# Stage two: score units recut to span far and near keys; stage three: indexer loads, their semaphores and issuing queue rearranged

A Trainium2 kernel in raw Bass, reviewed for correctness before it was run.

## The reference

~~~python
import math
import jax
import jax.numpy as jnp
from jax import lax
import numpy as np
D_MODEL = 1024
BATCH = 1
SEQ = 4096
DEPTH = 1
DEC_BATCH = 8
DEC_SEQ = 16
PAST_LEN = 1024
CHUNK = 64
HEAD_DIM = 64
H_A = 8
KVH_A = 2
G_A = H_A // KVH_A
WINDOW = 128
WIN_CHUNKS = WINDOW // CHUNK
H_B = 8
KVH_B = 2
G_B = H_B // KVH_B
H_IDX = 4
D_IDX = 64
TOPK_MAX = 256
Q_BLOCK = 128
N_BUCKETS = 32
MAX_DIST = 128
H_TOT = H_A + H_B
D_A = H_A * HEAD_DIM
D_B = H_B * HEAD_DIM
D_MIX = D_A + D_B
EPS = 1e-6
SPLIT_SIZES = (D_A, KVH_A * HEAD_DIM, KVH_A * HEAD_DIM, D_A,
               D_B, KVH_B * HEAD_DIM, KVH_B * HEAD_DIM, D_B,
               H_IDX * D_IDX, D_IDX, H_IDX)
N_IN = sum(SPLIT_SIZES)
SPLIT_POINTS = tuple(int(c) for c in np.cumsum(SPLIT_SIZES)[:-1])
kernel_name = 'hybrid_stream_swa_sink_dsa_step'
def rms_norm(x, g):
    xf = x.astype(jnp.float32)
    y = xf * lax.rsqrt(jnp.mean(xf * xf, axis=-1, keepdims=True) + EPS)
    return (y * g.astype(jnp.float32)).astype(x.dtype)
def rel_bucket(rel):
    nb = N_BUCKETS // 2
    max_exact = nb // 2
    side = jnp.where(rel > 0, nb, 0)
    n = jnp.abs(rel)
    nf = jnp.maximum(n, 1).astype(jnp.float32)
    large = max_exact + (jnp.log(nf / max_exact) / math.log(MAX_DIST / max_exact)
                         * (nb - max_exact)).astype(jnp.int32)
    large = jnp.minimum(large, nb - 1)
    return side + jnp.where(n < max_exact, n, large)
def project(x, norm_g, w_in, qn_a, kn_a, qn_b, kn_b):
    b, t, _ = x.shape
    h = rms_norm(x, norm_g)
    p = h @ w_in
    qa, ka, va, ga, qb, kb, vb, gb, qi, ki, wi = jnp.split(p, SPLIT_POINTS, axis=-1)
    qa = rms_norm(qa.reshape(b, t, KVH_A, G_A, HEAD_DIM), qn_a)
    ka = rms_norm(ka.reshape(b, t, KVH_A, HEAD_DIM), kn_a)
    va = va.reshape(b, t, KVH_A, HEAD_DIM)
    qb = rms_norm(qb.reshape(b, t, KVH_B, G_B, HEAD_DIM), qn_b)
    kb = rms_norm(kb.reshape(b, t, KVH_B, HEAD_DIM), kn_b)
    vb = vb.reshape(b, t, KVH_B, HEAD_DIM)
    qi = qi.reshape(b, t, H_IDX, D_IDX)
    return qa, ka, va, ga, qb, kb, vb, gb, qi, ki, wi
def sink_attention(q, k, v, bias, mask, sink):
    s = jnp.einsum('...qhgd,...khd->...hgqk', q, k).astype(jnp.float32) * (HEAD_DIM ** -0.5)
    s = s + bias.astype(jnp.float32).transpose(2, 0, 1).reshape(KVH_A, G_A, bias.shape[0], bias.shape[1])
    s = jnp.where(mask, s, -jnp.inf)
    sk = sink.astype(jnp.float32).reshape(KVH_A, G_A, 1, 1)
    m = jnp.maximum(jnp.max(s, axis=-1, keepdims=True), sk)
    p = jnp.exp(s - m)
    w = p / (jnp.sum(p, axis=-1, keepdims=True) + jnp.exp(sk - m))
    return jnp.einsum('...hgqk,...khd->...qhgd', w.astype(v.dtype), v)
def swa_prompt(q, k, v, sink, rel_bias):
    b, t = q.shape[:2]
    n_c = t // CHUNK
    pad = WIN_CHUNKS * CHUNK
    band = pad + CHUNK
    kc = jnp.pad(k, ((0, 0), (pad, 0), (0, 0), (0, 0))).reshape(b, n_c + WIN_CHUNKS, CHUNK, KVH_A, HEAD_DIM)
    vc = jnp.pad(v, ((0, 0), (pad, 0), (0, 0), (0, 0))).reshape(b, n_c + WIN_CHUNKS, CHUNK, KVH_A, HEAD_DIM)
    kband = jnp.concatenate([kc[:, j:j + n_c] for j in range(WIN_CHUNKS + 1)], axis=2)
    vband = jnp.concatenate([vc[:, j:j + n_c] for j in range(WIN_CHUNKS + 1)], axis=2)
    qc = q.reshape(b, n_c, CHUNK, KVH_A, G_A, HEAD_DIM)
    rel = jnp.arange(band)[None, :] - pad - jnp.arange(CHUNK)[:, None]
    bias = rel_bias[rel_bucket(rel)][..., :H_A]
    key_pos = jnp.arange(n_c)[:, None] * CHUNK + jnp.arange(band)[None, :] - pad
    mask = (key_pos >= 0)[None, :, None, None, None, :]
    o = sink_attention(qc, kband, vband, bias, mask, sink)
    w_keep = min(WINDOW, t)
    return o.reshape(b, t, D_A), k[:, t - w_keep:], v[:, t - w_keep:]
def swa_step(q, k, v, ck, cv, sink, rel_bias):
    b, ds = q.shape[:2]
    w = ck.shape[1]
    kk = jnp.concatenate([ck, k], axis=1)
    vv = jnp.concatenate([cv, v], axis=1)
    rel = jnp.arange(w + ds)[None, :] - w - jnp.arange(ds)[:, None]
    bias = rel_bias[rel_bucket(rel)][..., :H_A]
    o = sink_attention(q, kk, vv, bias, True, sink)
    return o.reshape(b, ds, D_A), kk[:, ds:], vv[:, ds:]
def dsa_attend(q, qi, wi, k_all, v_all, ki_all, t_pos, topk, rel_bias):
    bsz, l_keys = k_all.shape[:2]
    q_chunk = t_pos // CHUNK
    adm = (jnp.arange(l_keys) // CHUNK)[None, None, :] <= q_chunk[None, :, None]
    r = jax.nn.relu(jnp.einsum('bqhe,ble->bqhl', qi, ki_all).astype(jnp.float32))
    score = jnp.einsum('bqhl,bqh->bql', r, wi.astype(jnp.float32))
    score = jnp.where(adm, score, -jnp.inf)
    _, idx = lax.top_k(score, topk)
    valid = (idx // CHUNK) <= q_chunk[None, :, None]
    bi = jnp.arange(bsz)[:, None, None]
    kg = k_all[bi, idx]
    vg = v_all[bi, idx]
    s = jnp.einsum('bqhgd,bqkhd->bqhgk', q, kg).astype(jnp.float32) * (HEAD_DIM ** -0.5)
    bias = rel_bias[rel_bucket(idx - t_pos[None, :, None])][..., H_A:].astype(jnp.float32)
    bias = bias.reshape(idx.shape[0], idx.shape[1], idx.shape[2], KVH_B, G_B).transpose(0, 1, 3, 4, 2)
    s = jnp.where(valid[:, :, None, None, :], s + bias, -jnp.inf)
    w = jax.nn.softmax(s, axis=-1)
    return jnp.einsum('bqhgk,bqkhd->bqhgd', w.astype(v_all.dtype), vg)
def dsa_prompt(q, k, v, qi, ki, wi, rel_bias):
    b, t = q.shape[:2]
    topk = min(TOPK_MAX, t // 4)
    n_qb = t // Q_BLOCK
    def to_blocks(a):
        return jnp.moveaxis(a.reshape((b, n_qb, Q_BLOCK) + a.shape[2:]), 1, 0)
    def block(args):
        qb, qib, wib, t0 = args
        t_pos = t0 + jnp.arange(Q_BLOCK)
        return dsa_attend(qb, qib, wib, k, v, ki, t_pos, topk, rel_bias)
    o = lax.map(block, (to_blocks(q), to_blocks(qi), to_blocks(wi), jnp.arange(n_qb) * Q_BLOCK))
    return jnp.moveaxis(o, 0, 1).reshape(b, t, D_B)
def dsa_step(q, k, v, qi, ki, wi, ck, cv, cki, rel_bias):
    b, ds = q.shape[:2]
    past = ck.shape[1]
    kk = jnp.concatenate([ck, k], axis=1)
    vv = jnp.concatenate([cv, v], axis=1)
    kki = jnp.concatenate([cki, ki], axis=1)
    topk = min(TOPK_MAX, (past + ds) // 4)
    t_pos = past + jnp.arange(ds)
    o = dsa_attend(q, qi, wi, kk, vv, kki, t_pos, topk, rel_bias)
    return o.reshape(b, ds, D_B)
def merge(oa, ga, ob, gb, w_out):
    y = jnp.concatenate([oa * jax.nn.silu(ga), ob * jax.nn.silu(gb)], axis=-1)
    return y @ w_out
def setup_inputs(seed: int = 0) -> dict:
    key = jax.random.key(seed)
    ks = jax.random.split(key, 16)
    f = jnp.float32
    w_win = min(WINDOW, PAST_LEN)
    return {
        'x_prompt': jax.random.normal(ks[0], (BATCH, SEQ, D_MODEL), f),
        'x_sample': jax.random.normal(ks[1], (DEC_BATCH, DEC_SEQ, D_MODEL), f),
        'cache_a_k': jax.random.normal(ks[2], (DEPTH, DEC_BATCH, w_win, KVH_A, HEAD_DIM), f),
        'cache_a_v': jax.random.normal(ks[3], (DEPTH, DEC_BATCH, w_win, KVH_A, HEAD_DIM), f),
        'cache_b_k': jax.random.normal(ks[4], (DEPTH, DEC_BATCH, PAST_LEN, KVH_B, HEAD_DIM), f),
        'cache_b_v': jax.random.normal(ks[5], (DEPTH, DEC_BATCH, PAST_LEN, KVH_B, HEAD_DIM), f),
        'cache_b_kidx': jax.random.normal(ks[6], (DEPTH, DEC_BATCH, PAST_LEN, D_IDX), f),
        'norm_g': 1.0 + 0.02 * jax.random.normal(ks[7], (DEPTH, D_MODEL), f),
        'w_in': jax.random.normal(ks[8], (DEPTH, D_MODEL, N_IN), f) * D_MODEL ** -0.5,
        'q_norm_a': 1.0 + 0.02 * jax.random.normal(ks[9], (DEPTH, HEAD_DIM), f),
        'k_norm_a': 1.0 + 0.02 * jax.random.normal(ks[10], (DEPTH, HEAD_DIM), f),
        'q_norm_b': 1.0 + 0.02 * jax.random.normal(ks[11], (DEPTH, HEAD_DIM), f),
        'k_norm_b': 1.0 + 0.02 * jax.random.normal(ks[12], (DEPTH, HEAD_DIM), f),
        'sink_a': 0.5 * jax.random.normal(ks[13], (DEPTH, H_A), f),
        'rel_bias': 0.5 * jax.random.normal(ks[14], (N_BUCKETS, H_TOT), f),
        'w_out': jax.random.normal(ks[15], (DEPTH, D_MIX, D_MODEL), f) * D_MIX ** -0.5,
    }
def reference(x_prompt, x_sample, cache_a_k, cache_a_v, cache_b_k, cache_b_v, cache_b_kidx,
              norm_g, w_in, q_norm_a, k_norm_a, q_norm_b, k_norm_b, sink_a, rel_bias, w_out):
    xp, xs = x_prompt, x_sample
    pa_k, pa_v, pb_k, pb_v, pb_ki = [], [], [], [], []
    sa_k, sa_v, sb_k, sb_v, sb_ki = [], [], [], [], []
    for l in range(DEPTH):
        lw = (norm_g[l], w_in[l], q_norm_a[l], k_norm_a[l], q_norm_b[l], k_norm_b[l])
        qa, ka, va, ga, qb, kb, vb, gb, qi, ki, wi = project(xp, *lw)
        oa, ka_keep, va_keep = swa_prompt(qa, ka, va, sink_a[l], rel_bias)
        ob = dsa_prompt(qb, kb, vb, qi, ki, wi, rel_bias)
        xp = xp + merge(oa, ga, ob, gb, w_out[l])
        pa_k.append(ka_keep)
        pa_v.append(va_keep)
        pb_k.append(kb)
        pb_v.append(vb)
        pb_ki.append(ki)
        qa, ka, va, ga, qb, kb, vb, gb, qi, ki, wi = project(xs, *lw)
        oa, ka_buf, va_buf = swa_step(qa, ka, va, cache_a_k[l], cache_a_v[l], sink_a[l], rel_bias)
        ob = dsa_step(qb, kb, vb, qi, ki, wi, cache_b_k[l], cache_b_v[l], cache_b_kidx[l], rel_bias)
        xs = xs + merge(oa, ga, ob, gb, w_out[l])
        sa_k.append(ka_buf)
        sa_v.append(va_buf)
        sb_k.append(kb)
        sb_v.append(vb)
        sb_ki.append(ki)
    return (xp, xs,
            jnp.stack(pa_k), jnp.stack(pa_v), jnp.stack(pb_k), jnp.stack(pb_v), jnp.stack(pb_ki),
            jnp.stack(sa_k), jnp.stack(sa_v), jnp.stack(sb_k), jnp.stack(sb_v), jnp.stack(sb_ki))
_drawn_inputs = setup_inputs
def setup_inputs(seed=0):
    import zlib
    import numpy as np
    out = dict(_drawn_inputs(seed))
    spreads = {}
    factors = {'norm_g': 2.834, 'q_norm_a': 8.0, 'q_norm_b': 8.0, 'k_norm_b': 3.133, 'sink_a': 64.0}
    for name, (base, spread) in spreads.items():
        noise = np.random.default_rng([zlib.crc32(name.encode()), seed]).standard_normal(out[name].shape)
        drawn = base * np.exp(spread * noise) if base else spread * noise
        out[name] = jnp.asarray(drawn.astype(out[name].dtype))
    for name, factor in factors.items():
        out[name] = (out[name] * factor).astype(out[name].dtype)
    return out
~~~

## The kernel before

This version passed the check below.

Parts that the change does not touch are left out, as marked.

~~~python
from contextlib import ExitStack
import numpy as np
import concourse.bass as bass
from concourse import mybir
F32 = mybir.dt.float32
F32R = mybir.dt.float32r
BF16 = mybir.dt.bfloat16
I32 = mybir.dt.int32
ALU = mybir.AluOpType
ACT = mybir.ActivationFunctionType
AX = mybir.AxisListType
P = 128
D_MODEL = 1024
KC = D_MODEL // P
SEQ = 4096
BATCHES = 8
DEC = 16
PAST = 1024
CHUNK = 64
HD = 64
HEADS = 8
KVH = 2
GROUP = HEADS // KVH
IDX_HEADS = 4
WINDOW = 128
TOPK = 256
BUCKETS = 32
EPS = 1e-6
N_IN = 2884
TILES = SEQ // P
SAMPLE = TILES
STEP = 512
NEAR = 2 * P
NEG = -1e30
PAD = -3e38
FAR_MAX = SEQ
WIDE = FAR_MAX + NEAR
T_COLS = 10 * P
RAMP = 384
QA, KA, VA, GA = 0, 512, 640, 768
QB, KB, VB, GB = 1280, 1792, 1920, 2048
QI, KI, WI = 2560, 2816, 2880
HALF = 768
PQI, PKI, PWI = 1536, 1792, 1856
CLASSES = [(2 + 4 * c, min(6 + 4 * c, TILES), c + 1) for c in range(8)]
# ... lines 46 to 63 left out
def build(nc, x_prompt, x_sample, cache_a_k, cache_a_v, cache_b_k, cache_b_v, cache_b_kidx,
# ... lines 65 to 68 left out
    def scratch(name, shape, dt=F32):
        return nc.dram_tensor(name, shape, dt, kind="Internal").ap()
# ... lines 71 to 86 left out
GROUPS = ("kv", "qa", "qb", "idx", "ga", "gb")
COLS = {"qa": (0, 512), "qb": (512, 1024), "kv": (1024, 1536), "idx": (1536, 1860), "ga": (1860, 2372), "gb": (2372, 2884)}
PK, PV, PQI, PKI = 1024, 1280, 1536, 2048
N_PROJ = 2176
SLOTS = 12
BIG = float(2 ** 100)
TESTS = 32
# ... lines 94 to 103 left out
PIECE = {p: n for n, p in enumerate(pieces_in_order())}
# ... lines 105 to 109 left out
SCORED = {}
for _u in range(2, TILES + 1):
    SCORED[_u] = sum(IDX_HEADS * len(units(v)) for v in range(2, _u))
LATER = 10
LATER_FROM = 23
# ... lines 115 to 124 left out
PROJ = {}
# ... lines 126 to 146 left out
STEP_US = [step_us(_t) for _t in range(TILES + 12)]
STEP_START = [sum(STEP_US[:_t]) for _t in range(TILES + 12)]
def us_at(t, slot):
    return STEP_START[t] + STEP_US[t] * slot / SLOTS
def search_times(first, load, extra):
    times, ends, clock, n = {}, {}, 0.0, 0
    waiting = sorted(extra)
# ... lines 154 to 171 left out
ACT_AT, ACT_END = search_times(2, act_us, [])
DVE_AT, DVE_END = search_times(3, dve_us, [(ACT_END[a] + 1.0, close_us(a)) for a in ACT_END])
FOUND_AT, MASK_AT = {}, {}
# ... lines 175 to 180 left out
FAR_AWAY = 1e9
# ... lines 182 to 188 left out
def stage_one(nc, x_prompt, x_sample, norm_g, w_in, q_norm_a, k_norm_a, q_norm_b, k_norm_b,
# ... lines 190 to 192 left out
    with ExitStack() as ctx:
        def sb(name, shape, dt=F32):
            return ctx.enter_context(nc.sbuf_tensor(name, shape, dt))
        def sem(name):
            return ctx.enter_context(nc.semaphore(name))
# ... lines 198 to 232 left out
        bank = ctx.enter_context(nc.psum_tensor("bank", [P, 8 * STEP], F32))
# ... lines 234 to 271 left out
        xt = nc.dram_tensor("x_transposed", (LATER, P, D_MODEL), F32, kind="Internal").ap()
# ... lines 273 to 276 left out
        def _(sp):
            ringed = [0]
            sp.dma_start(ident[:, :], eye).then_inc(s_const, 16)
            sp.dma_start(x[0][:, :], x_prompt[0, 0:P]).then_inc(s_x[0], 16)
            sp.dma_start(wg[:, :], norm_g.rearrange("l (c p) -> p (l c)", p=P),
                         allow_slow_non_contiguous=True).then_inc(s_const, 16)
            src = w_in[0].rearrange("(c p) n -> c p n", p=P)
            for i in range(4):
# ... lines 285 to 303 left out
                if i == 0:
                    for a, (qg, kg) in enumerate(((q_norm_a, k_norm_a), (q_norm_b, k_norm_b))):
                        for v in range(KVH):
                            sp.dma_start(q_gain[v * HD:(v + 1) * HD, a:a + 1], qg.rearrange("l d -> d l"),
                                         allow_slow_non_contiguous=True).then_inc(s_const, 16)
                        sp.dma_start(k_gain[:, a, :, :], bass.AP(kg.tensor, 0, [[0, P], [0, KVH], [1, HD]])).then_inc(s_const, 16)
                    sp.dma_start(x[1][:, :], x_prompt[0, P:2 * P]).then_inc(s_x[1], 16)
            def from_ring(dst, rows=P, cols=STEP):
                n = ringed[0] % 2
                ringed[0] += 1
                sp.dma_start(dst, ring[n][0:rows, 0:cols]).then_inc(s_ring[n], 16)
            def store_q(a, t):
                sp.wait_ge(s_tc, PIECE["qb" if a else "qa", t] + 1)
                from_ring(qk_t[t, :, a * STEP:(a + 1) * STEP])
            def store_chosen(t):
                c, k = divmod(t - 2, 4)
                far, near = (c + 1) * STEP, (t - 1) * P
                sp.wait_ge(s_mask, t - 1)
                sp.dma_start(chosen[t, :, 0:near], mask[:, 0:near]).then_inc(s_ch, 16)
                sp.dma_start(chosen[t, :, far:far + NEAR], mask[:, near:near + NEAR]).then_inc(s_ch, 16)
            stored = [2]
            def chosen_until(us):
# ... lines 326 to 329 left out
            for t in range(TILES + 2):
# ... lines 331 to 343 left out
                if t <= TILES:
# ... lines 345 to 347 left out
                    if t < TILES:
                        sp.dma_start(b_v_prompt[0, 0].rearrange("t h d -> t (h d)")[rows], proj[:, PV + P:PV + 2 * P]).then_inc(s_kv, 16)
                    else:
                        sp.dma_start(b_v_sample[0].rearrange("b t h d -> (b t) (h d)"), proj[:, PV + P:PV + 2 * P]).then_inc(s_kv, 16)
# ... lines 352 to 358 left out
                if t < TILES:
                    sp.dma_start(b_kidx_prompt[0, 0][rows], proj[:, PKI:PKI + HD]).then_inc(s_ki, 16)
                else:
                    sp.dma_start(b_kidx_sample[0].rearrange("b t d -> (b t) d"), proj[:, PKI:PKI + HD]).then_inc(s_ki, 16)
# ... lines 363 to 376 left out
                if t < TILES:
                    sp.dma_start(b_k_prompt[0, 0].rearrange("t h d -> t (h d)")[rows], proj[:, PK + P:PK + 2 * P]).then_inc(s_kv, 16)
                else:
                    sp.dma_start(b_k_sample[0].rearrange("b t h d -> (b t) (h d)"), proj[:, PK + P:PK + 2 * P]).then_inc(s_kv, 16)
# ... lines 381 to 393 left out
                if t == TILES:
                    sp.dma_start(a_k_sample[0, :, WINDOW - DEC:].rearrange("b t h d -> b t (h d)"), proj[:, PK:PK + P]).then_inc(s_last, 16)
                    sp.dma_start(a_v_sample[0, :, WINDOW - DEC:].rearrange("b t h d -> b t (h d)"), proj[:, PV:PV + P]).then_inc(s_last, 16)
                    sp.dma_start(wi_new, weight[:, t % 2, :]).then_inc(s_last, 16)
            chosen_until(FAR_AWAY)
            for i in range(2):
# ... lines 400 to 405 left out
        def _(pe):
# ... lines 407 to 435 left out
            def transpose_indexer(t):
# ... lines 437 to 441 left out
                to = piece_bank("ik", t)
                pe.transpose(to[:, 0:P], proj[:, PKI:PKI + P], ident[:, :]).then_inc(s_tp, 1)
            def project(name, t, later):
                n = PROJ[name, t]
# ... lines 446 to 458 left out
                ins.then_inc(s_pg, 1)
            def score_units(u, slot):
                for j, (c, n) in enumerate(units(u)):
                    if unit_slot(u, j) != slot:
# ... lines 463 to 495 left out
        def _(act):
# ... lines 497 to 522 left out
            def evacuate(name, t):
# ... lines 524 to 544 left out
                if name == "idx":
                    scale = row_scale[:, t:t + 1]
                    act.activation(weight[:, t % 2, :], p_bank[n % 2][:, 320:324], f, scale=scale).then_inc(s_wi, 1)
                    five = p_bank[n % 2][:, 0:320].rearrange("p (h d) -> p h d", d=HD).unsqueeze(2).to_broadcast([P, 5, 2, HD])
                    act.activation(proj[:, PQI:N_PROJ].rearrange("p (h o d) -> p h o d", o=2, d=HD), five, f, scale=scale).then_inc(s_ev, 1)
# ... lines 550 to 692 left out
        def _(pool):
# ... lines 694 to 721 left out
            def add_scores(u, slot):
                last = len(units(u)) - 1
                for j, (c, n) in enumerate(units(u)):
# ... lines 725 to 741 left out
                    if j == last:
                        pool.wait_ge(s_pa, SCORED[u] + IDX_HEADS * (last + 1))
                        width = (u + 1) * P
                        pool.memset(row_of(u)[0:CHUNK, width - CHUNK:width], PAD).then_inc(s_sum, 1)
            scale_row(0)
            for t in range(TILES + 1):
# ... lines 748 to 755 left out
        def _(dve):
# ... lines 757 to 764 left out
            def sum_heads(t):
# ... lines 766 to 772 left out
                dve.wait_ge(s_dve, tick.n)
                dve.nop(nofuse=True).then_inc(s_hs, 1)
            def split_q(t):
                dve.wait_ge(s_tc, PIECE["iq", t] + 1)
# ... lines 777 to 781 left out
            def choose(a, known):
# ... lines 783 to 795 left out
                dve.wait_ge(s_dve, n)
                dve.nop(nofuse=True).then_inc(s_fin, 1)
                tick(dve.scalar_tensor_tensor(to, tie, BIG, to, ALU.mult, ALU.add))
                dve.wait_ge(s_dve, tick.n)
                dve.nop(nofuse=True).then_inc(s_mask, 1)
            def choose_act(a):
                row = row_of(a)
# ... lines 803 to 815 left out
                dve.wait_ge(s_dve, tick.n)
                dve.nop(nofuse=True).then_inc(s_taken, 1)
                choose(a, value)
            def background():
# ... lines 820 to 871 left out
CHOICE_STEPS = 31 * 3 + 20
def top_keys(nc, dve, step, score, picks, ties, bits, stat, weights, s_cand, s_cnt, act_share):
# ... lines 874 to 877 left out
    for i in range(31):
        step(dve.memset(weights[:, i:i + 1], float(1 << (30 - i))))
    def choose(width, start, picks_free):
        cols = act_share(width)
        mine = width - cols
# ... lines 883 to 919 left out
        step(dve.scalar_tensor_tensor(junk, row, left, junk, ALU.is_le, ALU.mult))
        step(dve.tensor_tensor(picks[:, 0:width], picks[:, 0:width], junk, ALU.add))
        return dve.tensor_scalar(picks[:, 0:width], picks[:, 0:width], 1.0, -NEG, ALU.subtract, ALU.mult)
    return choose
ROW = SEQ
A_WIDE = 2 * P
def a_keys(t):
    return P if t == 0 else A_WIDE
def near_of(t):
    return min(NEAR, (t + 1) * P)
def n_steps(n):
    t, k = divmod(n, 6)
    return 2 if k < 2 else -(-(t + 1) // 4)
def n_blocks(n, g):
    t, k = divmod(n, 6)
    return a_keys(t) // P if k < 2 else min(4, t + 1 - 4 * g)
def score_units(n):
    t, k = divmod(n, 6)
    if k < 2:
        return [(0, 0, GROUP * a_keys(t))]
    far = (t + 1) * P - near_of(t)
    cuts = [(c, min(2 * STEP, far - c)) for c in range(0, far, 2 * STEP)] + [(far, near_of(t))]
    return [(h, c, w) for h in range(2) for c, w in cuts]
def free_at(n, unit):
    h, c, w = unit
    t, k = divmod(n - 2, 6)
    if k < 2:
        per = 2 * a_keys(t)
        return 0 if h else min(-(-(c + w) // per), 2) - 1
    return -(-min(c + w, (t + 1) * P) // STEP) - 1
N_JOBS = 6 * TILES
PARTS = 4
PART = SEQ // PARTS
UNIT, UNITS_AT = {}, {}
for _n in range(2):
    for _j in range(len(score_units(_n))):
        UNIT[_n, _j] = len(UNIT)
for _n in range(N_JOBS):
    for _g in range(n_steps(_n)):
        UNITS_AT[_n, _g] = []
        if _n + 2 < N_JOBS:
            UNITS_AT[_n, _g] = [_j for _j, _u in enumerate(score_units(_n + 2)) if free_at(_n + 2, _u) == _g]
        for _j in UNITS_AT[_n, _g]:
            UNIT[_n + 2, _j] = len(UNIT)
# ... lines 964 to 966 left out
STEP_AT, FIRST_T = {}, {}
# ... lines 968 to 981 left out
EXPS = {0: 0}
# ... lines 983 to 989 left out
def stage_two(nc, rel_bias, sink_a, one_hot, eye, qk_t, gates, values, chosen, ramp, mixed, a_k_prompt, a_v_prompt):
    with ExitStack() as ctx:
        def sb(name, shape, dt=F32):
            return ctx.enter_context(nc.sbuf_tensor(name, shape, dt))
        def sem(name):
            return ctx.enter_context(nc.semaphore(name))
# ... lines 996 to 1024 left out
        bank = ctx.enter_context(nc.psum_tensor("bank2", [P, 8 * STEP], F32))
# ... lines 1026 to 1065 left out
        def _(sp):
            sp.dma_start(ident[:, :], eye).then_inc(s_c, 16)
            sp.dma_start(bias_in[:, :], rel_bias).then_inc(s_c, 16)
            sp.dma_start(hot_in[:, :], one_hot).then_inc(s_c, 16)
            sp.dma_start(sink[:, :], bass.AP(sink_a.tensor, 0, [[0, P], [1, HEADS]])).then_inc(s_c, 16)
            sp.dma_start(far_bias[:, :], bass.AP(rel_bias.tensor, 15 * 2 * HEADS + HEADS, [[0, P], [1, HEADS]])).then_inc(s_c, 16)
            def load_keys(i):
                many = PART // P
                for vh in range(KVH):
                    for half in range(2):
                        sp.dma_start(row[vh][half * HD:(half + 1) * HD, 1, i * PART:(i + 1) * PART].rearrange("p (o n) -> p o n", n=P),
                                     qk_t[i * many:(i + 1) * many, vh * HD:(vh + 1) * HD, 9 * P:10 * P].rearrange("o p n -> p o n")).then_inc(s_kraw[i], 16)
            def load_part(i):
                many = PART // P
                sp.dma_start(v[:, i * many:(i + 1) * many, :],
                             values[i * many:(i + 1) * many, :, P:2 * P].rearrange("o p n -> p o n")).then_inc(s_v[i], 16)
            sp.wait_ge(s_zero, 1)
            def load_q(t):
                if t:
                    sp.wait_ge(s_unit, units_of_job(6 * t - 5))
                for half in range(KVH):
                    rows = slice(half * HD, (half + 1) * HD)
                    sp.dma_start(qa[rows, half, :, :], qk_t[t, rows, 0:4 * P].rearrange("p (g n) -> p g n", g=GROUP)).then_inc(s_qa, 16)
                if t:
                    sp.dma_start(ka[:, :, :], qk_t[t - 1:t + 1, :, 8 * P:9 * P].rearrange("o p n -> p o n")).then_inc(s_ka, 16)
# ... lines 1091 to 1104 left out
            def load_mask(t):
                c = (t - 2) // 4
                far, near = (c + 1) * STEP, (t - 1) * P
                sp.wait_ge(s_used, units_of_job(6 * t - 7))
                sp.wait_ge(s_near, t - 1)
                sp.dma_start(mask[t % 2][:, 0:near], chosen[t, :, 0:near]).then_inc(s_m[t % 2], 16)
                sp.dma_start(mask[t % 2][:, near:near + NEAR], chosen[t, :, far:far + NEAR]).then_inc(s_m[t % 2], 16)
            load_q(0)
            load_keys(0)
# ... lines 1114 to 1118 left out
            for a in range(2):
                sp.dma_start(table[:, a, :, :], bass.AP(ramp.tensor, a * HEADS * RAMP + 127,
                                                        [[2 * HEADS * RAMP - 1, P], [RAMP, HEADS], [1, NEAR]])).then_inc(s_tab, 16)
            load_part(0)
            load_values(1)
# ... lines 1124 to 1149 left out
        def _(pool):
            for t in range(TILES):
# ... lines 1152 to 1158 left out
                if t >= 2:
                    pool.wait_ge(s_m[t % 2], 32 * (t // 2))
                else:
                    pool.wait_ge(s_zero, 1)
                if t:
                    pool.wait_ge(s_used, units_of_job(6 * t - 1))
                else:
                    pool.wait_ge(s_tabm, 1)
                pool.tensor_tensor(near_bias[:, :, NEAR - n:], table[:, 1, :, NEAR - n:],
                                   mask[t % 2][:, width - n:width].unsqueeze(1).to_broadcast([P, HEADS, n]), ALU.add).then_inc(s_near, 1)
        @block.tensor
        def _(pe):
            pe.wait_ge(s_c, 16 * 5)
            pe.matmul(bank[0:2 * HEADS, 0:383], bias_in[:, :], hot_in[:, :], start=True, stop=True).then_inc(s_ramp, 1)
            pe.wait_ge(s_rampc, 1)
            def score(n, j):
# ... lines 1175 to 1177 left out
                if at >= 2:
                    pe.wait_ge(s_used, at - 1)
                s = slots[at % 2]
                if k < 2:
# ... lines 1182 to 1262 left out
        def _(act):
# ... lines 1264 to 1269 left out
            def exponential(n, i):
# ... lines 1271 to 1285 left out
                act.activation(at, at, ACT.Exp, bias=bias, accum_out=out).then_inc(s_exp, 1)
            def many(n):
                return 2 * GROUP if n % 6 < 2 else len(exp_pieces(n))
            def sums_free(n):
# ... lines 1290 to 1318 left out
        def _(dve):
# ... lines 1320 to 1327 left out
            dve.wait_ge(s_dve, tick.n)
            dve.nop(nofuse=True).then_inc(s_zero, 1)
            dve.wait_ge(s_ramp, 1)
            dve.tensor_copy(ramp_sb[:, :], bank[0:2 * HEADS, 0:383]).then_inc(s_rampc, 1)
# ... lines 1332 to 1338 left out
            dve.wait_ge(s_tab, 16 * 2)
            dve.wait_ge(s_c, 16 * 5)
            tick(dve.memset(table[0:CHUNK, 0, :, NEAR - CHUNK:NEAR], NEG))
            tick(dve.memset(table[CHUNK:P, 0, :, 0:CHUNK], NEG))
            tick(dve.tensor_tensor(table[:, 1], table[:, 1], far_bias[:, :].unsqueeze(2).to_broadcast([P, HEADS, NEAR]), ALU.subtract))
            dve.wait_ge(s_dve, tick.n)
            dve.nop(nofuse=True).then_inc(s_tabm, 1)
            def use(n, j):
                t, k = divmod(n, 6)
                h, c, w = score_units(n)[j]
                at = UNIT[n, j]
                s = slots[at % 2]
                dve.wait_ge(s_unit, at + 1)
                if k < 2:
                    keys = a_keys(t)
                    heads = row[n % 2][:, 0, 0:GROUP * keys].rearrange("p (h n) -> p h n", h=GROUP)
                    dve.tensor_tensor(heads, s[:, 0:GROUP * keys].rearrange("p (h n) -> p h n", h=GROUP),
                                      table[:, 0, k * GROUP:(k + 1) * GROUP, A_WIDE - keys:], ALU.add).then_inc(s_used, 1)
                    dve.wait_ge(s_used, at + 1)
                    m = tick(dve.tensor_reduce(part[:, n % 2, 0, 0:GROUP], heads, AX.X, ALU.max))
                    dve.wait_ge(s_dve, m)
                    m = tick(dve.tensor_tensor(part[:, n % 2, 0, 0:GROUP], part[:, n % 2, 0, 0:GROUP], sink[:, k * GROUP:(k + 1) * GROUP], ALU.max))
                    dve.wait_ge(s_dve, m)
                    if n >= 2:
                        dve.wait_ge(s_exp, EXPS[n - 1])
                    dve.tensor_scalar(top[:, n % 2, 0:GROUP], part[:, n % 2, 0, 0:GROUP], -1.0, None, ALU.mult).then_inc(s_top, 1)
                    return
                i = j % (len(score_units(n)) // 2)
                if c + w == (t + 1) * P:
                    dve.wait_ge(s_near, t + 1)
                    more = near_bias[:, 2 * (k - 2) + h, NEAR - w:]
                else:
                    dve.wait_ge(s_m[t % 2], 32 * (t // 2))
                    more = mask[t % 2][:, c:c + w]
                dve.nop(nofuse=True)
                dve.tensor_tensor_reduce(row[n % 2][:, h, c:c + w], s[:, 0:w], more, 1.0, PAD, ALU.add, ALU.max,
                                         part[:, n % 2, h, i:i + 1]).then_inc(s_used, 1)
            def finish_top(n):
                many = len(score_units(n)) // 2
                dve.wait_ge(s_used, units_of_job(n))
                dve.wait_ge(s_exp, EXPS[n - 1])
                dve.tensor_reduce(top[:, n % 2, 0:2], part[:, n % 2, :, 0:many], AX.X, ALU.max, negate=True).then_inc(s_top, 1)
            def scale_gate(t, b):
                dve.wait_ge(s_gate, 16 * (t + 1))
                if b == 0:
                    dve.wait_ge(s_sink, HEADS * (t + 1))
                    dve.wait_ge(s_exp, EXPS[6 * t + 2])
                    m = tick(dve.tensor_tensor(total[:, :], a_sums[:, :], lsink[:, :], ALU.add))
                else:
                    dve.wait_ge(s_exp, EXPS[6 * t + 6])
                    m = tick(dve.tensor_reduce(total[:, :], b_sums[:, :, 0:-(-(t + 1) // 8)], AX.X, ALU.add))
                dve.wait_ge(s_dve, m)
                m = tick(dve.reciprocal(rinv[:, :], total[:, :]))
                dve.wait_ge(s_dve, m)
# ... lines 1393 to 1430 left out
NEW = BATCHES * DEC
S_WIDE = PAST + DEC
S_NEAR = WINDOW + DEC
S_TILES = PAST // P
S_FAR = S_WIDE - S_NEAR
HALVES = 2 * TILES + 2
B_FROM = 20
FIRST_TEST = 4
TESTS_A_HALF = 3
# ... lines 1440 to 1454 left out
TURNED = {name: n for n, name in enumerate(turned_in_order())}
def stage_last(nc, x_prompt, x_sample, w_out, mixed, cache_a_k, cache_a_v, cache_b_k, cache_b_v, cache_b_kidx, rel_bias, sink_a, eye,
               qk_t, gates, values, qi_t, ki_t, wi_new, chosen, ramp, y_prompt, y_sample, a_k_sample, a_v_sample):
    with ExitStack() as ctx:
        def sb(name, shape, dt=F32):
            return ctx.enter_context(nc.sbuf_tensor(name, shape, dt))
        def sem(name):
            return ctx.enter_context(nc.semaphore(name))
        PAIRS = BATCHES // 2
# ... lines 1464 to 1509 left out
        sum_b = sb("sum3_b", [P, BATCHES])
        rinv_b = sb("rinv3_b", [P, BATCHES])
        bank = ctx.enter_context(nc.psum_tensor("bank3", [P, 8 * STEP], F32))
        y_bank = [bank[:, i * STEP:(i + 1) * STEP] for i in range(2)]
        t_bank = [bank[:, (2 + i) * STEP:(3 + i) * STEP] for i in range(2)]
        slot = bank[:, 4 * STEP:7 * STEP]
        oT = bank[:, 7 * STEP:8 * STEP]
        s_c = sem("small_loaded3")
        s_w = [sem(f"wo_loaded_{i}") for i in range(KC)]
        s_m = [sem(f"mix_loaded_{i}") for i in range(2)]
        s_x = [sem(f"x_in_loaded_{i}") for i in range(2)]
        s_y = sem("y_projected")
        s_sum = sem("y_summed")
        s_out = [sem(f"y_stored_{i}") for i in range(2)]
        s_z = sem("q_zeroed3")
        s_kidx = sem("indexer_cache_loaded")
        s_qidx = sem("indexer_q_loaded")
        s_raw = [sem(f"keys_loaded3_{i}") for i in range(2)]
        s_q = sem("q_spread3")
        s_tab = sem("table_loaded3")
        s_gate = sem("gate_loaded3")
        s_v = sem("values_loaded3")
        s_vb = sem("cache_values_loaded3")
        s_mask = sem("mask_loaded3")
        s_t = sem("turned3")
        s_tc = sem("turned_copied3")
        s_is = sem("indexer_scored3")
        s_ir = sem("indexer_relu3")
        s_id = sem("indexer_summed3")
        s_pick = sem("picks_ready3")
        s_picked = sem("picks_stored3")
# ... lines 1541 to 1556 left out
        def _(sp):
            def load(t):
# ... lines 1559 to 1561 left out
                if t < TILES:
                    sp.dma_start(m[u][:, :], mixed[t]).then_inc(s_m[u], 16)
                if t >= 2:
                    sp.wait_ge(s_out[u], 16 * (t // 2))
                of = x_prompt[0, t * P:(t + 1) * P] if t < TILES else x_sample.rearrange("b t d -> (b t) d")
                sp.dma_start(x[u][:, :], of).then_inc(s_x[u], 16)
            def store(t):
                sp.wait_ge(s_sum, 2 * t + 2)
                to = y_prompt[0, t * P:(t + 1) * P] if t < TILES else y_sample.rearrange("b t d -> (b t) d")
                sp.dma_start(to, x[t % 2][:, :]).then_inc(s_out[t % 2], 16)
            def load_keys(n):
                if n >= 2:
                    sp.wait_ge(s_tc, TURNED["keys_b", 2 * (n - 3) + 1] + 1 if n >= 3 else TURNED["keys_a", 1] + 1)
                of = cache_a_k[0].rearrange("b p h d -> p b (h d)") if n == 0 else cache_b_k[0, n - 1].rearrange("(t p) h d -> p t (h d)", p=P)
                sp.dma_start(raw[n % 2][:, :, :], of).then_inc(s_raw[n % 2], 16)
            sp.dma_start(ident[:, :], eye).then_inc(s_c, 16)
            for b in range(BATCHES):
                sp.dma_start(cache[:, :, b, :], cache_b_kidx[0, b].rearrange("(t p) d -> p t d", p=P)).then_inc(s_kidx, 16)
            sp.wait_ge(s_z, 1)
            for b in range(BATCHES):
                rows = slice((b % 2) * HD, (b % 2 + 1) * HD)
                sp.dma_start(qidx[rows, b // 2, :, b * DEC:(b + 1) * DEC],
                             qi_t.rearrange("d (h n) -> d h n", h=IDX_HEADS)[:, :, b * DEC:(b + 1) * DEC]).then_inc(s_qidx, 16)
                sp.dma_start(kidxT[rows, b // 2, PAST:], ki_t[:, b * DEC:(b + 1) * DEC]).then_inc(s_qidx, 16)
            sp.dma_start(weight[:, :], wi_new).then_inc(s_qidx, 16)
            load(0)
            for c in range(KC):
                sp.dma_start(w[:, c, :], w_out[0, c * P:(c + 1) * P, :]).then_inc(s_w[c], 16)
            load(1)
            sp.dma_start(q_in[:, :, :, :], qk_t[SAMPLE, :, 0:8 * P].rearrange("p (a g n) -> p a g n", a=2, g=GROUP)).then_inc(s_c, 16)
            sp.dma_start(k_new[:, :, :, :], qk_t[SAMPLE, :, 8 * P:10 * P].rearrange("p (a b n) -> p a b n", a=2, b=BATCHES)).then_inc(s_c, 16)
            load_keys(0)
            load_keys(1)
            sp.dma_start(gate[:, :], gates[SAMPLE]).then_inc(s_gate, 16)
            for o in range(8):
                rows, h = slice(o * DEC, (o + 1) * DEC), head_of(o)
                for a in range(2):
                    sp.dma_start(table[rows, a, :], bass.AP(ramp.tensor, (a * HEADS + h) * RAMP + 127,
                                                            [[2 * HEADS * RAMP - 1, DEC], [1, S_NEAR]])).then_inc(s_tab, 16)
                sp.dma_start(sink[rows, :], bass.AP(sink_a.tensor, h, [[0, DEC], [1, 1]])).then_inc(s_tab, 16)
                sp.dma_start(far_bias[rows, :], bass.AP(rel_bias.tensor, 15 * 2 * HEADS + HEADS + h, [[0, DEC], [1, 1]])).then_inc(s_tab, 16)
            sp.dma_start(v_a[:, :, :], cache_a_v[0].rearrange("b p h d -> p b (h d)")).then_inc(s_v, 16)
            for a in range(2):
# ... lines 1605 to 1607 left out
            for t in range(TILES + 1):
                if t == 3:
                    sp.wait_ge(s_is, IDX_HEADS)
                    for b in range(BATCHES):
                        sp.dma_start(v_b[:, b, :, :], cache_b_v[0, b].rearrange("(t p) h d -> p t (h d)", p=P)).then_inc(s_vb, 16)
                if t == 9:
# ... lines 1614 to 1616 left out
                    for o in range(8):
                        sp.dma_start(mask[o * DEC:(o + 1) * DEC, :, :],
                                     chosen[SAMPLE, :, 0:S_WIDE].rearrange("(b i) n -> i b n", i=DEC)).then_inc(s_mask, 16)
                if 2 <= t - B_FROM // 2 + 2 <= BATCHES:
                    load_keys(t - B_FROM // 2 + 2)
                store(t)
                if t + 2 <= TILES:
                    load(t + 2)
            for i in range(2):
                sp.wait_ge(s_out[i], 16 * ((TILES + 2 - i) // 2))
            sp.wait_ge(s_win, 32)
        @block.gpsimd
        def _(pool):
            pool.memset(qidx[:, :, :, :], 0.0).then_inc(s_z, 1)
            pool.memset(q[:, :, :, :], 0.0).then_inc(s_z, 1)
            pool.wait_ge(s_z, 2)
            pool.wait_ge(s_c, 48)
            for a in range(2):
                for vh in range(KVH):
                    rows = slice(vh * HD, (vh + 1) * HD)
                    spread = q[rows, a].rearrange("p b (v r c i) -> p v r b c i", v=KVH, r=2, i=DEC)
                    dense = q_in[rows, a].rearrange("p (c r) (b i) -> p r b c i", r=2, i=DEC)
                    for par in range(2):
                        pool.tensor_copy(spread[:, vh, par], dense[:, par]).then_inc(s_q, 1)
        @block.tensor
        def _(pe):
            def turn(name, pairs_in):
                n = TURNED[name]
                if n >= 2:
                    pe.wait_ge(s_tc, n - 1)
                for j, (rows, held) in enumerate(pairs_in):
                    ins = pe.transpose(t_bank[n % 2][0:rows, j * P:(j + 1) * P], held, ident[:, :])
                ins.then_inc(s_t, 1)
            def turn_indexer_keys():
                pe.wait_ge(s_c, 48)
                pe.wait_ge(s_kidx, 16 * BATCHES)
                for n in range(8):
                    p, t0 = divmod(4 * n, S_TILES)
                    turn(("kidx", n), [(P, cache[:, t, 2 * p:2 * p + 2, :].rearrange("p b d -> p (b d)")) for t in range(t0, t0 + 4)])
            def score_indexer(h):
                if h == 0:
                    pe.wait_ge(s_tc, TURNED["kidx", 7] + 1)
                    pe.wait_ge(s_qidx, 16 * (2 * BATCHES + 1))
                elif h == 1:
                    pe.wait_ge(s_id, 1)
                else:
                    pe.wait_ge(s_ir, h - 1)
                for c in range(0, S_WIDE, STEP):
                    n = min(STEP, S_WIDE - c)
                    for p in range(PAIRS):
                        ins = pe.matmul(slot[:, c:c + n], qidx[:, p, h, :], kidxT[:, p, c:c + n], start=(p == 0), stop=(p == PAIRS - 1))
                ins.then_inc(s_is, 1)
            def turn_keys(n):
                pe.wait_ge(s_raw[n % 2], 16 * (n // 2 + 1))
                for i in range(2):
                    turn(("keys_a", i) if n == 0 else ("keys_b", 2 * (n - 1) + i), [(P, raw[n % 2][:, 4 * i + j, :]) for j in range(4)])
            def score_a():
                pe.wait_ge(s_q, 8)
                pe.wait_ge(s_tc, TURNED["keys_a", 1] + 1)
                pe.wait_ge(s_ir, IDX_HEADS - 1)
                for b in range(BATCHES):
                    c = b // 3 * STEP + b % 3 * S_NEAR
                    pe.matmul(slot[:, c:c + P], q[:, 0, b, :], kT_a[:, b, :], start=True, stop=True)
                    ins = pe.matmul(slot[:, c + P:c + S_NEAR], q[:, 0, b, :], k_new[:, 0, b, :], start=True, stop=True)
                ins.then_inc(s_sa, 1)
            def score_b(b):
                pe.wait_ge(s_tc, TURNED["keys_b", 2 * b + 1] + 1)
                if b:
                    pe.wait_ge(s_ub, 2 * b)
                else:
                    pe.wait_ge(s_ua, 3)
                for c in range(0, PAST, STEP):
                    pe.matmul(slot[:, c:c + STEP], q[:, 1, b, :], kT_b[b % 2][:, c:c + STEP], start=True, stop=True)
                pe.matmul(slot[:, PAST:S_WIDE], q[:, 1, b, :], k_new[:, 1, b, :], start=True, stop=True).then_inc(s_sb, 1)
            def turn_a():
                pe.wait_ge(s_na, 1)
# ... lines 1693 to 1722 left out
            def project(k):
                t, i = divmod(k, 2)
                if t < TILES:
                    pe.wait_ge(s_m[t % 2], 16 * (t // 2 + 1))
                else:
                    pe.wait_ge(s_mix, 2)
# ... lines 1729 to 1753 left out
                if batch_at(k, 0) is not None:
                    turn_keys(batch_at(k, 0) + 1)
                if batch_at(k, 4) is not None:
                    turn_b(batch_at(k, 4))
                if batch_at(k, 1) is not None:
                    score_b(batch_at(k, 1))
                if batch_at(k, 5) is not None:
                    apply(1, batch_at(k, 5))
                project(k)
        @block.scalar
        def _(act):
            def copy(name, dst, rows=P, cols=STEP):
                n = TURNED[name]
                act.wait_ge(s_t, n + 1)
                act.activation(dst, t_bank[n % 2][0:rows, 0:cols], ACT.Copy).then_inc(s_tc, 1)
            for n in range(8):
                p, t0 = divmod(4 * n, S_TILES)
                copy(("kidx", n), kidxT[:, p, t0 * P:(t0 + 4) * P])
            for h in range(1, IDX_HEADS):
                act.wait_ge(s_is, h + 1)
                if h >= 2:
                    act.wait_ge(s_id, h)
                act.activation(relu[:, :], slot[:, 0:S_WIDE], ACT.Relu).then_inc(s_ir, 1)
            for i in range(2):
                copy(("keys_a", i), kT_a[:, 4 * i:4 * i + 4, :].rearrange("p b n -> p (b n)"))
            for i in range(2):
                copy(("gate", i), gT[:, 4 * i:4 * i + 4, :].rearrange("p b n -> p (b n)"))
            act.wait_ge(s_ta, 2)
            for b in range(BATCHES):
                at = row_a[:, b, :]
                act.activation(at, at, ACT.Exp, bias=top_a[:, b:b + 1], accum_out=sum_a[:, 0, b:b + 1]).then_inc(s_ea, 1)
# ... lines 1785 to 1809 left out
        def _(dve):
# ... lines 1811 to 1814 left out
            def sum_scores(h):
                if h == 0:
                    dve.wait_ge(s_is, 1)
                    dve.tensor_scalar(score[:, :], slot[:, 0:S_WIDE], 0.0, weight[:, 0:1], ALU.max, ALU.mult).then_inc(s_id, 1)
                else:
                    dve.wait_ge(s_ir, h)
                    dve.scalar_tensor_tensor(score[:, :], relu[:, :], weight[:, h:h + 1], score[:, :], ALU.mult, ALU.add).then_inc(s_id, 1)
                dve.wait_ge(s_id, h + 1)
            def test(i):
# ... lines 1824 to 1884 left out
            def use_b(b):
# ... lines 1886 to 1894 left out
                dve.wait_ge(s_ub, 2 * b + 2)
                dve.tensor_reduce(top_b[:, b:b + 1], part_b[:, b, :], AX.X, ALU.max, negate=True).then_inc(s_tb, 1)
            def scale_b(b):
                dve.wait_ge(s_eb, b + 1)
# ... lines 1899 to 1931 left out
_INS = ["x_prompt", "x_sample", "cache_a_k", "cache_a_v", "cache_b_k", "cache_b_v", "cache_b_kidx", "norm_g",
        "w_in", "q_norm_a", "k_norm_a", "q_norm_b", "k_norm_b", "sink_a", "rel_bias", "w_out"]
_OUTS = [(1, SEQ, D_MODEL), (BATCHES, DEC, D_MODEL),
# ... lines 1935 to 1938 left out
def kernel(**inputs):
# ... lines 1940 to 1945 left out
    args = [nc.dram_tensor(n, a.shape, mybir.dt.from_np(a.dtype), kind="ExternalInput").ap() for n, a in arrays.items()]
    outs = [nc.dram_tensor(f"out_{i}", s, F32, kind="ExternalOutput").ap() for i, s in enumerate(_OUTS)]
# ... lines 1948 to 1951 left out
~~~

## The change

In the second stage, the score units of a sparse-attention job are cut over the whole key width in pieces of up to 1024 columns. The short near unit disappears, and a unit that covers both far and near keys gets its bias in two vector instructions, listed by `biased_parts`. In the last stage, the TensorEngine starts turning the indexer cache as soon as the identity and one pair of batches have landed, using one semaphore per pair. The small indexer query, key and weight loads move to the ScalarEngine's queue, so the sync queue no longer stalls on the zeroing of `qidx`.

~~~diff
--- before.py
+++ after.py
@@ -936,11 +936,22 @@
 def score_units(n):
     t, k = divmod(n, 6)
     if k < 2:
         return [(0, 0, GROUP * a_keys(t))]
-    far = (t + 1) * P - near_of(t)
-    cuts = [(c, min(2 * STEP, far - c)) for c in range(0, far, 2 * STEP)] + [(far, near_of(t))]
-    return [(h, c, w) for h in range(2) for c, w in cuts]
+    width = (t + 1) * P
+    first = min(STEP, width) if -(-width // STEP) % 2 else 0
+    cuts = [(0, first)] if first else []
+    cuts += [(c, min(2 * STEP, width - c)) for c in range(first, width, 2 * STEP)]
+    return [(h, c, w) for c, w in cuts for h in range(2)]
+def biased_parts(n):
+    t = n // 6
+    far, parts = (t + 1) * P - near_of(t), []
+    for h, c, w in score_units(n):
+        if h == 0 and c < far:
+            parts.append((c, min(c + w, far) - c, False))
+        if h == 0 and c + w > far:
+            parts.append((max(c, far), c + w - max(c, far), True))
+    return parts
 def free_at(n, unit):
     h, c, w = unit
     t, k = divmod(n - 2, 6)
     if k < 2:
@@ -1362,20 +1373,22 @@
                     if n >= 2:
                         dve.wait_ge(s_exp, EXPS[n - 1])
                     dve.tensor_scalar(top[:, n % 2, 0:GROUP], part[:, n % 2, 0, 0:GROUP], -1.0, None, ALU.mult).then_inc(s_top, 1)
                     return
-                i = j % (len(score_units(n)) // 2)
-                if c + w == (t + 1) * P:
-                    dve.wait_ge(s_near, t + 1)
-                    more = near_bias[:, 2 * (k - 2) + h, NEAR - w:]
-                else:
-                    dve.wait_ge(s_m[t % 2], 32 * (t // 2))
-                    more = mask[t % 2][:, c:c + w]
-                dve.nop(nofuse=True)
-                dve.tensor_tensor_reduce(row[n % 2][:, h, c:c + w], s[:, 0:w], more, 1.0, PAD, ALU.add, ALU.max,
-                                         part[:, n % 2, h, i:i + 1]).then_inc(s_used, 1)
+                parts = [(i, at) for i, at in enumerate(biased_parts(n)) if c <= at[0] < c + w]
+                for i, (c0, w0, near) in parts:
+                    if near:
+                        dve.wait_ge(s_near, t + 1)
+                        more = near_bias[:, 2 * (k - 2) + h, NEAR - (t + 1) * P + c0:NEAR - (t + 1) * P + c0 + w0]
+                    else:
+                        dve.wait_ge(s_m[t % 2], 32 * (t // 2))
+                        more = mask[t % 2][:, c0:c0 + w0]
+                    dve.nop(nofuse=True)
+                    ins = dve.tensor_tensor_reduce(row[n % 2][:, h, c0:c0 + w0], s[:, c0 - c:c0 - c + w0], more, 1.0, PAD, ALU.add, ALU.max,
+                                                   part[:, n % 2, h, i:i + 1])
+                ins.then_inc(s_used, 1)
             def finish_top(n):
-                many = len(score_units(n)) // 2
+                many = len(biased_parts(n))
                 dve.wait_ge(s_used, units_of_job(n))
                 dve.wait_ge(s_exp, EXPS[n - 1])
                 dve.tensor_reduce(top[:, n % 2, 0:2], part[:, n % 2, :, 0:many], AX.X, ALU.max, negate=True).then_inc(s_top, 1)
             def scale_gate(t, b):
@@ -1521,9 +1534,10 @@
         s_y = sem("y_projected")
         s_sum = sem("y_summed")
         s_out = [sem(f"y_stored_{i}") for i in range(2)]
         s_z = sem("q_zeroed3")
-        s_kidx = sem("indexer_cache_loaded")
+        s_id0 = sem("identity_loaded3")
+        s_kidx = [sem(f"indexer_cache_loaded_{i}") for i in range(PAIRS)]
         s_qidx = sem("indexer_q_loaded")
         s_raw = [sem(f"keys_loaded3_{i}") for i in range(2)]
         s_q = sem("q_spread3")
         s_tab = sem("table_loaded3")
@@ -1573,18 +1587,11 @@
                 if n >= 2:
                     sp.wait_ge(s_tc, TURNED["keys_b", 2 * (n - 3) + 1] + 1 if n >= 3 else TURNED["keys_a", 1] + 1)
                 of = cache_a_k[0].rearrange("b p h d -> p b (h d)") if n == 0 else cache_b_k[0, n - 1].rearrange("(t p) h d -> p t (h d)", p=P)
                 sp.dma_start(raw[n % 2][:, :, :], of).then_inc(s_raw[n % 2], 16)
-            sp.dma_start(ident[:, :], eye).then_inc(s_c, 16)
+            sp.dma_start(ident[:, :], eye).then_inc(s_id0, 16)
             for b in range(BATCHES):
-                sp.dma_start(cache[:, :, b, :], cache_b_kidx[0, b].rearrange("(t p) d -> p t d", p=P)).then_inc(s_kidx, 16)
-            sp.wait_ge(s_z, 1)
-            for b in range(BATCHES):
-                rows = slice((b % 2) * HD, (b % 2 + 1) * HD)
-                sp.dma_start(qidx[rows, b // 2, :, b * DEC:(b + 1) * DEC],
-                             qi_t.rearrange("d (h n) -> d h n", h=IDX_HEADS)[:, :, b * DEC:(b + 1) * DEC]).then_inc(s_qidx, 16)
-                sp.dma_start(kidxT[rows, b // 2, PAST:], ki_t[:, b * DEC:(b + 1) * DEC]).then_inc(s_qidx, 16)
-            sp.dma_start(weight[:, :], wi_new).then_inc(s_qidx, 16)
+                sp.dma_start(cache[:, :, b, :], cache_b_kidx[0, b].rearrange("(t p) d -> p t d", p=P)).then_inc(s_kidx[b // 2], 16)
             load(0)
             for c in range(KC):
                 sp.dma_start(w[:, c, :], w_out[0, c * P:(c + 1) * P, :]).then_inc(s_w[c], 16)
             load(1)
@@ -1629,9 +1636,9 @@
         def _(pool):
             pool.memset(qidx[:, :, :, :], 0.0).then_inc(s_z, 1)
             pool.memset(q[:, :, :, :], 0.0).then_inc(s_z, 1)
             pool.wait_ge(s_z, 2)
-            pool.wait_ge(s_c, 48)
+            pool.wait_ge(s_c, 32)
             for a in range(2):
                 for vh in range(KVH):
                     rows = slice(vh * HD, (vh + 1) * HD)
                     spread = q[rows, a].rearrange("p b (v r c i) -> p v r b c i", v=KVH, r=2, i=DEC)
@@ -1647,12 +1654,12 @@
                 for j, (rows, held) in enumerate(pairs_in):
                     ins = pe.transpose(t_bank[n % 2][0:rows, j * P:(j + 1) * P], held, ident[:, :])
                 ins.then_inc(s_t, 1)
             def turn_indexer_keys():
-                pe.wait_ge(s_c, 48)
-                pe.wait_ge(s_kidx, 16 * BATCHES)
+                pe.wait_ge(s_id0, 16)
                 for n in range(8):
                     p, t0 = divmod(4 * n, S_TILES)
+                    pe.wait_ge(s_kidx[p], 32)
                     turn(("kidx", n), [(P, cache[:, t, 2 * p:2 * p + 2, :].rearrange("p b d -> p (b d)")) for t in range(t0, t0 + 4)])
             def score_indexer(h):
                 if h == 0:
                     pe.wait_ge(s_tc, TURNED["kidx", 7] + 1)
@@ -1670,8 +1677,9 @@
                 pe.wait_ge(s_raw[n % 2], 16 * (n // 2 + 1))
                 for i in range(2):
                     turn(("keys_a", i) if n == 0 else ("keys_b", 2 * (n - 1) + i), [(P, raw[n % 2][:, 4 * i + j, :]) for j in range(4)])
             def score_a():
+                pe.wait_ge(s_c, 32)
                 pe.wait_ge(s_q, 8)
                 pe.wait_ge(s_tc, TURNED["keys_a", 1] + 1)
                 pe.wait_ge(s_ir, IDX_HEADS - 1)
                 for b in range(BATCHES):
@@ -1765,8 +1773,15 @@
             def copy(name, dst, rows=P, cols=STEP):
                 n = TURNED[name]
                 act.wait_ge(s_t, n + 1)
                 act.activation(dst, t_bank[n % 2][0:rows, 0:cols], ACT.Copy).then_inc(s_tc, 1)
+            act.wait_ge(s_z, 1)
+            for b in range(BATCHES):
+                rows = slice((b % 2) * HD, (b % 2 + 1) * HD)
+                act.dma_start(qidx[rows, b // 2, :, b * DEC:(b + 1) * DEC],
+                              qi_t.rearrange("d (h n) -> d h n", h=IDX_HEADS)[:, :, b * DEC:(b + 1) * DEC]).then_inc(s_qidx, 16)
+                act.dma_start(kidxT[rows, b // 2, PAST:], ki_t[:, b * DEC:(b + 1) * DEC]).then_inc(s_qidx, 16)
+            act.dma_start(weight[:, :], wi_new).then_inc(s_qidx, 16)
             for n in range(8):
                 p, t0 = divmod(4 * n, S_TILES)
                 copy(("kidx", n), kidxT[:, p, t0 * P:(t0 + 4) * P])
             for h in range(1, IDX_HEADS):
~~~

## The check

The check is the build for the chip, then a run in the instruction-level simulator with its race detector on. The run must end, and the outputs must be finite and agree with the reference within bounds. The ways it can end:

A. it passes
B. a data race: two accesses to the same memory (SBUF, PSUM or DRAM) that nothing orders, a PSUM bank conflict among them
C. a semaphore race: a wait that different increments can meet, or an increment or clear that is not ordered with a wait and can change what the wait sees
D. deadlock or hang: instructions wait on each other for ever, whether the build finds the cycle, the simulator stops, or the run times out
E. NaN or inf turns up in an output or on the way
F. wrong values: finite, but they differ from the reference by more than the check allows
G. a read of memory that was never written or still holds another tile's data, or an access out of bounds
H. the build refuses the kernel: no space, an operand or instruction that the hardware rules do not allow, or a check of the builder such as low-precision accumulation
I. the chip stops the program with an error

## The review, before the run

**Unit cuts.** With ceil(width/512) odd, the first cut is 512 columns (or the whole width if that is smaller). Otherwise cuts of 1024 start at 0.
- t=0 gives (0,128), t=3 (0,512), t=4 (0,640), t=8 (0,512),(512,640), t=31 four cuts of 1024.
- No unit exceeds the 1024 columns that the old far units already used. With two or more steps the last unit is at least 640 wide, so the 256 near columns always lie inside it.

**`biased_parts`.** Each cut gives at least one part, so `ins` is always bound.
- t=2 gives (0,128,far),(128,256,near). t=0 and t=1 give only a near part.
- The near slice starts at `NEAR - (t+1)*P + c0`, which is `NEAR - near_of(t)` and ends at NEAR.
- The comprehension's `at` does not overwrite the outer `at`.
- The largest count is 5 (t=31: 1024, 1024, 1024, 768, 256; t=24 also gives 5). The old code also reached 5 (four far cuts plus near). The declaration of `part` is not shown, but a fixed size that held the old index holds the new one.

**`s_used`.** It still rises once per unit, in a sparse-attention job on the last instruction of the unit. `pe.wait_ge(s_used, at - 1)`, `units_of_job`, the mask reload and the pool's near-bias wait therefore keep their meaning. Units of a job still occupy one contiguous run of `UNIT`.

**Unincremented first instruction.** In a mixed unit the far `tensor_tensor_reduce` has no increment of its own. VectorE is strict FIFO (the Trainium skill, PSUM page), so completion of the near instruction implies completion of the far one. The kernel already relies on this on the TensorEngine: `score_a` increments only its last matmul. `finish_top` waits for `s_used` before reading `part`. The two instructions write disjoint row columns and disjoint `part` columns.

**Row reuse.** `free_at` uses c+w, and the new ends give a step within `n_steps`.
- Odd step counts end at steps 0, 2, 4 and so on; even counts end at 1, 3, 5 and so on.
- After an A job, head 1 is free at step 0 and head 0 at step 0 or 1, as before. The last j was already not the last unit there, so `units_of_job` cannot depend on it.
- Empty steps also existed before.

**Mask and near waits.** The far part waits `s_m[t % 2]` at 32*(t//2), the near part `s_near` at t+1. Each has its own `nop`. The next mask load waits for every unit of tile t, so no later increment can meet the wait. No new cycle appears.

**Keys across a 1024 boundary.** At t=8 the unit (512,640) crosses a part boundary. The old near unit 896..1152 did too, so the readiness wait, which is not shown, must already cover c+w or t.

**Last-stage counts.**
- `s_id0` receives 16 and PE waits 16.
- `s_kidx[p]` receives two loads, and PE waits 32, the full total. p = n//2, matching `b // 2`.
- `s_c` now receives only `q_in` and `k_new`, 32 in all. The pool waits 32, and `score_a` gains the same wait before reading `k_new`. `score_b` needs `k_new` later.
- A hidden wait of 48 would hang; none is visible.

**Loads on the ScalarEngine queue.** `act.wait_ge(s_z, 1)` orders the `qidx` loads after its memset. There are 17 loads into `s_qidx`, and PE waits 16*17. DVE reads `weight` only after `s_is`, which follows that wait. `kidxT` loads write columns from PAST on; the activation copies write 0..1023. Plain copies from ACT are HWDGE just as from SP (the Trainium skill, DMA page). The stage-one DRAM sources need the existing stage boundary, which SBUF reuse also needs.

**Numerics.** The same sums and maxima are formed; only the grouping of the maximum changes.

Least trusted place: the pair of `tensor_tensor_reduce` instructions under one `s_used` increment, together with the undisplayed size of `part`.

A 0.82, B 0.05, C 0.02, D 0.04, E 0.01, F 0.02, G 0.02, H 0.02, I 0.00

Forecast: A.

## The result

The version passed the check. It also gave the right result on a Trainium2 chip.

## Which parts matter

Each of these was run through the same check:

- the change without its part at lines 1366 to 1377 (from `i = j % (len(score_units(n)) // 2)`) of the kernel before: was refused by the build ("AssertionError: custom_op TENSOR_TENSOR_REDUCE_ADD_MAX: free size mismatch: AP[0] has 384 elements per partition, AP[2] has 128 elements per partition /   line 84, in build: stage_two(nc, rel_bias, sink_a, one_hot, eye, qk_t, gates, values, chosen, ramp, mixed, a_k_prompt, a_v_prompt) /   line 1329, in stage_two: @block.vector")
- the change without its part at lines 1674 to 1769 (from `pe.wait_ge(s_q, 8)`) of the kernel before: deadlocked ("DeadlockException: Deadlock detected! / simulate(): machine quiescent with 42 timeline(s) still parked — deadlock: /   core 0 I-50945: parked on SemWait { wait: SyncWait { sync_type: semaphore, id: 195, ant_name: Some("y_summed"), wait_mode: sem_ge_imm, wait_value: Some(2), wait_reg: None }, receive_overhead_ns: 0 }")

## Why

**One increment for two reductions.** A unit that spans far and near keys now runs two `tensor_tensor_reduce` instructions. Only the last carries `ins.then_inc(s_used, 1)`.
- `s_used` still rises once per unit, so `pe.wait_ge(s_used, at - 1)` and every `units_of_job` wait keep their meaning. An increment on both would have let the TensorEngine overwrite a score slot before it was read (not run).
- The two instructions write disjoint columns of `row` and of `part`, so neither needs the other's result.
- VectorE runs its queue in order, so the far reduction should be done when the increment on the later, near one fires. The pass and the right result on the chip support this; no run isolates it.

**Bias slices and the recut.** The leave-out run at lines 1366 to 1377 shows that the cuts and their consumer must change together.
- For t=2 the width is 384, which is one 512-column step, so the only cut is (0, 384).
- The old code would take `near_bias[:, 2 * (k - 2) + h, NEAR - w:]` with 256 - 384 = -128. That is the last 128 columns, and the build refused 384 against 128.
- For t=0 and t=1 the old slice still fits: 128 and 256 columns.
- The new code gives t=2 the parts (0, 128, far) and (128, 256, near).

**Column of `part`.** Units are now ordered cut by cut, with both heads inside each cut. The old `j % (len(score_units(n)) // 2)` assumed all of head 0 first.
- With four cuts, head 0 would have j = 0, 2, 4, 6 and so columns 0, 2, 0, 2: some overwritten, some stale (not run).
- The new index comes from `enumerate(biased_parts(n))`, which counts head 0 only.
- `many = len(biased_parts(n))` matches it. At t=31 there are five parts, the same number the old cuts gave.

**Indexer cache.** Each `s_kidx[p]` receives two loads, and `pe.wait_ge(s_kidx[p], 32)` waits for the full total. For n = 0 to 7, `divmod(4 * n, S_TILES)` gives p = n // 2.
- One shared semaphore with staged thresholds would have been unsound. The Trainium skill's DMA page says that early engine completions of a later load can fill the count of an earlier one.
- The identity has its own `s_id0` for the same reason.

**`s_c`.** In the last stage it falls from three loads to two, and every visible wait on it there is 32. A wait left at 48 would never be met (not run). The new wait in `score_a` is also covered indirectly: the pool passes `s_c` at 32 before the copies that raise `s_q` to 8.

**Loads on the ScalarEngine.** `act.wait_ge(s_z, 1)` keeps the `qidx` loads after the memset, as the sync engine's wait did before. The pool runs that memset first and waits for nothing before it, so no cycle appears.
- There are 17 loads, which matches `16 * (2 * BATCHES + 1)` = 272.
- The leave-out run at lines 1674 to 1769 removes them, while the sync queue no longer has them, so `s_qidx` gets no increment.
- On PE, `score_indexer(0)` waits for 272. On the sync queue, `store(0)` comes after all its preloads and waits for `s_sum` at 2, which matches the semaphore and value in the deadlock message. The link from PE to that sum passes through lines left out above.

**Not settled.** That second run removes the `score_a` wait together with the loads, so it says nothing about the wait alone. No run leaves out the recut of `score_units` alone or the semaphore splits alone.

## On a chip

A simulator pass alone leaves open whether the far reduction's writes have always landed when the near reduction's increment fires, since the code gives the first no semaphore; stale reads have been measured on trn2 where a Vector instruction reads what the Vector instruction just before it wrote with no semaphore between them, which is a related case but not this one, since neither reduction reads the other's result and `finish_top` waits for `s_used`. Here the version also gave the right result on a Trainium2 chip, which is evidence but not proof for every timing.

## The review in hindsight

The forecast was right. The steps that support it are the counts: `s_used` once per unit, 17 loads against 272, two loads against 32, two `s_c` loads against 32, and the parts that `biased_parts` gives. The failing t=2 case of the first leave-out run is the one worked out as "t=2 gives (0,128,far),(128,256,near)".

One argument was weaker than it read. "The kernel already relies on this on the TensorEngine" is no support for VectorE, which is another engine. The strict-FIFO statement carried that point alone, and the run and the chip confirmed the outcome.

The review also did not spell out that the new cut-by-cut order breaks the old `j % (len(score_units(n)) // 2)` index, and it did not note that the new `score_a` wait is already implied through `s_q`.

## What to carry to other kernels

When a list of work units is recut or reordered, go through every consumer that derives a width, a slice or an index from it. In the first leave-out run the start of the old slice went negative at t=2 and the build refused it.

When loads move to another queue, count the increments in their new place against the unchanged wait: with the loads missing, the kernel deadlocked, and the wait named in the message was on another semaphore. To start on part of a set of DMAs early, give each part its own semaphore and wait for its full total, because shared counts can be filled by later transfers.
